# A change to a kernel

A Trainium2 kernel in Tile for eight cores. Each change is traced through the code before it is run; then its result is given, and at the end why.

## The inputs

From the reference program:

~~~python
D_MODEL = 2048
BATCH = 1
SEQ = 512
DEPTH = 2
N_EVEN = (DEPTH + 1) // 2
N_ODD = DEPTH // 2
W_A = D_MODEL // 2
W_B = D_MODEL // 2
HEAD_DIM = 64
CONV_A = 3
CONV_B = 31
W_C = D_MODEL
POOL_WINDOWS = (2, 4, 8, 16)
N_POOL_GROUPS = len(POOL_WINDOWS)
G_C = W_C // N_POOL_GROUPS
EVEN_IN = 4 * W_A + 3 * W_B
ODD_IN = 2 * W_C
EPS = 1e-6
kernel_name = "hybrid_shortconv_conformer_pool_sandwich"
_drawn_inputs = setup_float32
def setup_float32(seed: int = 0) -> dict:
    key = jax.random.key(0)
    ks = jax.random.split(key, 24)
    f32 = jnp.float32
    def nrm(k, shape, scale):
        return jax.random.normal(k, shape, f32) * scale
    def gain(k, shape):
        return 1.0 + 0.05 * jax.random.normal(k, shape, f32)
    return {
        "x": jax.random.normal(ks[0], (BATCH, SEQ, D_MODEL), f32),
        "e_norm_pre": gain(ks[1], (N_EVEN, D_MODEL)),
        "e_norm_post": gain(ks[2], (N_EVEN, D_MODEL)),
        "e_w_in": nrm(ks[3], (N_EVEN, D_MODEL, EVEN_IN), D_MODEL ** -0.5),
        "e_a_conv": nrm(ks[4], (N_EVEN, CONV_A, W_A), CONV_A ** -0.5),
        "e_b_conv": nrm(ks[5], (N_EVEN, CONV_B, W_B), CONV_B ** -0.5),
        "e_b_conv_bias": nrm(ks[6], (N_EVEN, W_B), 0.02),
        "e_b_ln_g": gain(ks[7], (N_EVEN, W_B)),
        "e_b_ln_b": nrm(ks[8], (N_EVEN, W_B), 0.02),
        "e_w_out": nrm(ks[9], (N_EVEN, W_A + W_B, D_MODEL), (W_A + W_B) ** -0.5),
        "o_norm_pre": gain(ks[10], (N_ODD, D_MODEL)),
        "o_norm_post": gain(ks[11], (N_ODD, D_MODEL)),
        "o_w_in": nrm(ks[12], (N_ODD, D_MODEL, ODD_IN), D_MODEL ** -0.5),
        "o_c_w": nrm(ks[13], (N_ODD, N_POOL_GROUPS, G_C, G_C), G_C ** -0.5),
        "o_c_b": nrm(ks[14], (N_ODD, N_POOL_GROUPS, G_C), 0.02),
        "o_c_scale": gain(ks[15], (N_ODD, W_C)),
        "o_w_out": nrm(ks[16], (N_ODD, W_C, D_MODEL), W_C ** -0.5),
    }
def setup_float32(seed=0):
    import zlib
    import numpy as np
    out = dict(_drawn_inputs(seed))
    spreads = {}
    factors = {'e_b_conv_bias': 3.101, 'e_b_ln_b': 6.75}
    for name, (base, spread) in spreads.items():
        noise = np.random.default_rng([zlib.crc32(name.encode()), seed]).standard_normal(out[name].shape)
        drawn = base * np.exp(spread * noise) if base else spread * noise
        out[name] = __import__('jax').numpy.asarray(drawn.astype(out[name].dtype))
    for name, factor in factors.items():
        out[name] = (out[name] * factor).astype(out[name].dtype)
    return out
def setup_inputs():
    return {k: jnp.asarray(v).astype(jnp.bfloat16) for k, v in setup_float32(0).items()}
~~~

## The kernel

This version passes the check below. Lines that stand in the diff are not repeated here, as marked.

~~~python
import contextlib
from concourse import mybir
import concourse.bass as bass
AF = mybir.ActivationFunctionType
ALU = mybir.AluOpType
AX = mybir.AxisListType
ALL = ("core_a", "core_b", "hbm")
EPS = 1e-6
D = 2048
WB = 1024
def input_shard_spec():
    return {
        "e_norm_post": (None, ALL),
        "e_a_conv": (None, None, ALL),
        "e_b_conv": (None, None, ALL),
        "e_b_conv_bias": (None, ALL),
        "e_b_ln_g": (None, ALL),
        "e_b_ln_b": (None, ALL),
        "e_w_out": (None, None, ALL),
        "o_norm_pre": (None, ALL),
        "o_norm_post": (None, ALL),
        "o_c_w": (None, ("core_a", "core_b"), None, "hbm"),
        "o_c_b": (None, ("core_a", "core_b"), "hbm"),
        "o_c_scale": (None, ALL),
        "o_w_out": (None, None, ALL),
    }
def kernel(tc, ins, outs):
    nc = tc.nc
    bf = mybir.dt.bfloat16
    f32 = mybir.dt.float32
    i32 = mybir.dt.int32
    x, out = ins["x"], outs[0]
# ... lines 33 to 52 stand in the diff
        wo1 = P.tile([128, 16, 256], bf, name="wo1")
# ... lines 54 to 105 stand in the diff
            ("cb", ins["o_c_b"][0, 0].rearrange("(k p) -> k p", p=128)),
            ("cs", ins["o_c_scale"][0].rearrange("(k p) -> k p", p=128)),
# ... lines 108 to 117 stand in the diff
        nc.vector.memset(ones[:], 1.0)
        nc.vector.memset(mhalf[:], -0.5)
        nc.gpsimd.affine_select(
            out=ident[:], in_=ones[:], pattern=[[-1, 128]], compare_op=ALU.is_equal,
            fill=0.0, base=0, channel_multiplier=1,
        )
        wtab = P.tile([128, 8], f32, name="wtab")
# ... lines 125 to 173 stand in the diff
                    out=dgB[j][:], in0=ident[:], scalar1=col("bconv", j), scalar2=0.5, op0=ALU.mult, op1=ALU.mult
                )
            for j in range(3):
# ... lines 177 to 218 stand in the diff
                nc.tensor.matmul(
# ... lines 220 to 226 stand in the diff
        def lnstat(h, sq):
            pst = PM.tile([128, 512], f32, name="pm")
            for tt in range(2):
                sl = slice(tt * 128, tt * 128 + 128)
                nc.tensor.matmul(pst[:, tt : tt + 1], lhsT=cbt[h][:, sl], rhs=ones[:, 0:1], start=True, stop=True)
                nc.tensor.matmul(pst[:, 2 + tt : 3 + tt], lhsT=sq[:, sl], rhs=ones[:, 0:1], start=True, stop=True)
            st = W.tile([128, 4], f32, name="lst")
            nc.vector.tensor_copy(st[:], pst[:, 0:4])
            return st
        def lnsend(h, st):
            cc.remote_dma_broadcast_einops(lnr[h][:], st[:], remote_sem=sem(), repeat="R p f -> S p R f")
            cc.wait_inc(S[-1], 16, acquire=[lnr[h][:]])
        def sum8(dst, src):
            nc.vector.tensor_reduce(out=dst, in_=src.rearrange("p r f -> p f r"), axis=AX.X, op=ALU.add)
        def lnscal(h):
            sm = W.tile([128, 4], f32, name="lsm")
            sum8(sm[:], lnr[h][:])
            mu = W.tile([128, 2], f32, name="lmu")
            nc.vector.tensor_scalar(out=mu[:], in0=sm[:, 0:2], scalar1=1.0 / WB, scalar2=None, op0=ALU.mult)
            ex = W.tile([128, 2], f32, name="lex")
            nc.vector.tensor_scalar(
                out=ex[:], in0=sm[:, 2:4], scalar1=1.0 / WB, scalar2=EPS, op0=ALU.mult, op1=ALU.add
            )
            m2 = W.tile([128, 2], f32, name="lm2")
            nc.vector.tensor_tensor(out=m2[:], in0=mu[:], in1=mu[:], op=ALU.mult)
            var = W.tile([128, 2], f32, name="lvar")
            nc.vector.tensor_tensor(out=var[:], in0=ex[:], in1=m2[:], op=ALU.subtract)
            nc.vector.tensor_scalar(out=var[:], in0=var[:], scalar1=EPS, scalar2=None, op0=ALU.max)
            a = W.tile([128, 2], f32, name="la")
            pw(a[:], var[:])
            b = W.tile([128, 2], f32, name="lb")
# ... lines 258 to 264 stand in the diff
                        out=dg[:, i, tt], in0=ident[:], scalar1=s[:, tt : tt + 1], scalar2=None, op0=ALU.mult
                    )
            return dg
        def lnapply(h, dg, sbz):
            pb = PM.tile([128, 512], f32, name="pm")
            for i in range(2):
                nc.tensor.matmul(
# ... lines 272 to 424 stand in the diff
                nc.vector.scalar_tensor_tensor(
                    out=b[:, :, lo:272], in0=a[:, :, lo - d : 272 - d], scalar=win[:, 2 + j : 3 + j],
                    in1=a[:, :, lo:272], op0=ALU.mult, op1=ALU.add,
                )
# ... lines 429 to 435 stand in the diff
            cc.remote_dma_broadcast_einops(pl[h][:], pd[:], remote_sem=sem(), repeat="R p c f -> S p R c f")
# ... lines 437 to 549 stand in the diff
~~~

## The check

Each version is built for the chip and then run in the instruction-level simulator with its race detector on. The run must end, and the outputs must be finite and agree with the reference within bounds. A version can fail by a data race, a semaphore race, a deadlock, NaN or inf, wrong values, a read of memory that it has not written, or a refusal by the build. The simulator fills memory that was never written with NaN and refuses most reads of bytes that still belong to an earlier tile. Tile gives a tile its slot at its first write; tiles of one tag take their slots in the order in which the code first writes them, while other ready work may be reordered; a deadlock over slots is found when the kernel is built. The race detector takes semaphore waits and drains, with what follows from them, as order. Queue order serves between TensorE's matmuls and transposes, except in the row-tile case below; on another engine it does not order a compute instruction's write after an earlier compute instruction's read, whatever the distance. It also counts as data races, when nothing orders them, two engines on one PSUM bank and 32-partition quadrant, reads included; two matmuls from different row tiles of one tiling mode into one bank and quadrant; and two Pool instructions in which different Q7 cores both read or both write the same 16 partitions, the cores being counted from each operand's start partition. A wait on an engine's compute instruction covers its earlier compute instructions. Most reads of SBUF or PSUM bytes last written under another tensor's name are refused, padding included.

## Change 1, to the kernel above

~~~diff
--- before.py
+++ after.py
@@ -33,20 +33,19 @@
     pid = nc.partition_id()
     PSUM = bass.MemoryType.PSUM
     PE = mybir.EngineType.PE
+    SYNC = mybir.DependencyInfo(mybir.DependencyClass.Sync, mybir.DependencyReason.DATA)
+    def after(inst, other):
+        tc.add_manual_dep(inst.ins, other.ins.name, SYNC, reason="pace")
     with (
         tc.tile_pool(name="sb", bufs=1) as P,
         tc.tile_pool(name="wk", bufs=2) as W,
-        contextlib.ExitStack() as early_stack,
-        contextlib.ExitStack() as late_stack,
         tc.tile_pool(name="pacc", bufs=4, space=PSUM) as PA,
         tc.tile_pool(name="ptr", bufs=2, space=PSUM) as PT,
         tc.tile_pool(name="pms", bufs=2, space=PSUM) as PM,
     ):
-        E = early_stack.enter_context(tc.tile_pool(name="early", bufs=1))
-        L = None
-        xs = [E.tile([128, 2048], bf, name=f"xs{t}") for t in range(4)]
-        hT = [E.tile([128, 16, 256], bf, name=f"hT{h}") for h in range(2)]
-        w0 = [E.tile([128, 16, 128], bf, name=f"w0_{b}") for b in range(7)]
+        xt = P.tile([64, 2048], bf, name="xt")
+        hT = [P.tile([128, 8, 16, 32], bf, name=f"hT{h}") for h in range(2)]
+        w0 = [P.tile([128, 16, 128], bf, name=f"w0_{b}") for b in range(7)]
         wo0 = P.tile([128, 16, 256], bf, name="wo0")
         w1 = [P.tile([128, 16, 256], bf, name=f"w1_{b}") for b in range(2)]
         cw = P.tile([128, 4, 256], bf, name="cw")
@@ -54,52 +53,39 @@
         xo = P.tile([128, 4, 256], bf, name="xo")
         gp0 = P.tile([128, 256], bf, name="gp0")
         gp1 = P.tile([128, 256], bf, name="gp1")
-        prm = E.tile([128, 128], bf, name="prm")
+        g0r = P.tile([16, 128], bf, name="g0r")
+        prm = P.tile([64, 128], bf, name="prm")
         uA = [P.tile([128, 8, 256], bf, name=f"uA{h}") for h in range(2)]
         uB = [P.tile([128, 8, 256], bf, name=f"uB{h}") for h in range(2)]
-        h1 = [P.tile([128, 8, 2, 256], bf, name=f"h1_{h}") for h in range(2)]
+        h1 = [P.tile([128, 2, 8, 2, 128], bf, name=f"h1_{h}") for h in range(2)]
         pl = [P.tile([128, 8, 2, 256], bf, name=f"pl{h}") for h in range(2)]
-        u1 = [P.tile([128, 8, 2, 256], bf, name=f"u1_{h}") for h in range(2)]
-        orx = pl
+        u1 = [
+            hT[q // 2].rearrange("p r k t -> p (r k t)").rearrange("p (q r c t) -> p q r c t", q=2, r=8, c=2)[:, q % 2]
+            for q in range(4)
+        ]
+        orx = [pl[q // 2].rearrange("p r c f -> p (r c f)").rearrange("p (q r f) -> p q r f", q=2, r=8)[:, q % 2] for q in range(4)]
         lnr = [P.tile([128, 8, 4], f32, name=f"lnr{h}") for h in range(2)]
-        ysr = [P.tile([128, 8, 6], f32, name=f"ysr{h}") for h in range(2)]
-        zsr = [P.tile([128, 8, 2], f32, name=f"zsr{h}") for h in range(2)]
+        ysr = [P.tile([128, 8, 4], f32, name=f"ysr{q}") for q in range(4)]
+        zsr = [P.tile([128, 8, 1], f32, name=f"zsr{q}") for q in range(4)]
         xv = x[0].rearrange("(t p) d -> p t d", p=128)
         wv = ins["e_w_in"][0].rearrange("(k p) (b n) -> p k b n", p=128, b=7)
         AX_, AB_, AC_, AZ_, BV_, BG_, BZ_ = range(7)
-        nc.sync.dma_start(out=xs[0][:], in_=xv[:, 0])
-        nc.sync.dma_start(out=xs[1][:], in_=xv[:, 1])
-        def load_w0(b, ks):
-            for k0 in range(0, 16, ks):
-                nc.sync.dma_start(
-                    out=w0[b][:, k0 : k0 + ks],
-                    in_=wv[:, k0 : k0 + ks, b, bass.ds(pid * 128, 128)],
-                )
-        for k0 in range(0, 16, 8):
-            for b in (BG_, BV_):
-                nc.sync.dma_start(
-                    out=w0[b][:, k0 : k0 + 8],
-                    in_=wv[:, k0 : k0 + 8, b, bass.ds(pid * 128, 128)],
-                )
-        nc.sync.dma_start(out=xs[2][:], in_=xv[:, 2])
-        nc.sync.dma_start(out=xs[3][:], in_=xv[:, 3])
-        for b in (AZ_, AX_, AC_, AB_, BZ_):
-            load_w0(b, 16)
-        nc.sync.dma_start(out=xo[:], in_=xv[:, :, bass.ds(pid * 256, 256)])
-        nc.sync.dma_start(out=wo0[:], in_=ins["e_w_out"][0].rearrange("(k p) n -> p k n", p=128))
-        w1v = ins["o_w_in"][0].rearrange("(k p) (b n) -> p k b n", p=128, b=2)
-        for b in range(2):
-            nc.sync.dma_start(out=w1[b][:], in_=w1v[:, :, b, bass.ds(pid * 256, 256)])
-        nc.sync.dma_start(out=cw[:], in_=ins["o_c_w"][0, 0].rearrange("(k p) n -> p k n", p=128))
-        nc.sync.dma_start(out=wo1[:], in_=ins["o_w_out"][0].rearrange("(k p) n -> p k n", p=128))
+        dma = nc.sync.dma_start
+        dma(out=xt[0:32], in_=x[0][bass.ds(pid * 32, 32), :])
+        dma(out=xt[32:64], in_=x[0][bass.ds(pid * 32 + 256, 32), :])
+        dma(out=g0r[:], in_=ins["e_norm_pre"][0].rearrange("(k p) -> k p", p=128))
+        def load_w0(b, k0, k1):
+            return dma(out=w0[b][:, k0:k1], in_=wv[:, k0:k1, b, bass.ds(pid * 128, 128)])
+        load_w0(BG_, 0, 8)
+        load_w0(BG_, 8, 16)
+        held = [load_w0(BV_, 0, 8)]
         rows = {}
         nrow = 0
         nc.vector.memset(prm[:], 0.0)
         for name, ap in (
-            ("g0", ins["e_norm_pre"][0].rearrange("(k p) -> k p", p=128)),
-            ("aconv", ins["e_a_conv"][0]),
             ("bconv", ins["e_b_conv"][0]),
             ("bbias", ins["e_b_conv_bias"][:, :]),
+            ("aconv", ins["e_a_conv"][0]),
             ("lng", ins["e_b_ln_g"][:, :]),
             ("lnb", ins["e_b_ln_b"][:, :]),
             ("g1", ins["o_norm_pre"][0].rearrange("(k p) -> k p", p=128)),
@@ -108,10 +94,30 @@
         ):
             n = ap.shape[0]
             rows[name] = nrow
-            nc.gpsimd.dma_start(out=prm[nrow : nrow + n, :], in_=ap)
+            dma(out=prm[nrow : nrow + n, :], in_=ap)
             nrow += n
-        nc.gpsimd.dma_start(out=gp0[:], in_=ins["e_norm_post"][0].partition_broadcast(128))
-        nc.gpsimd.dma_start(out=gp1[:], in_=ins["o_norm_post"][0].partition_broadcast(128))
+        gate = load_w0(BV_, 8, 16)
+        paced = [gate]
+        for b in (AX_, AC_, AZ_, AB_, BZ_):
+            paced.append(load_w0(b, 0, 16))
+        paced.append(dma(out=xo[:], in_=xv[:, :, bass.ds(pid * 256, 256)]))
+        dma(out=gp0[:], in_=ins["e_norm_post"][0].partition_broadcast(128))
+        dma(out=gp1[:], in_=ins["o_norm_post"][0].partition_broadcast(128))
+        wo0v = ins["e_w_out"][0].rearrange("(k p) n -> p k n", p=128)
+        w1v = ins["o_w_in"][0].rearrange("(k p) (b n) -> p k b n", p=128, b=2)
+        wo1v = ins["o_w_out"][0].rearrange("(k p) n -> p k n", p=128)
+        for k0 in (8, 0):
+            paced.append(dma(out=wo0[:, k0 : k0 + 8], in_=wo0v[:, k0 : k0 + 8]))
+        for b in range(2):
+            for k0 in (0, 8):
+                paced.append(
+                    dma(out=w1[b][:, k0 : k0 + 8], in_=w1v[:, k0 : k0 + 8, b, bass.ds(pid * 256, 256)])
+                )
+        paced.append(dma(out=cw[:], in_=ins["o_c_w"][0, 0].rearrange("(k p) n -> p k n", p=128)))
+        for k0 in (0, 8):
+            paced.append(dma(out=wo1[:, k0 : k0 + 8], in_=wo1v[:, k0 : k0 + 8]))
+        for i in range(2, len(paced)):
+            after(paced[i], paced[i - 2])
         ident = P.tile([128, 128], bf, name="ident")
         ones = P.tile([128, 128], bf, name="ones")
         mhalf = P.tile([128, 2], f32, name="mhalf")
@@ -125,49 +131,70 @@
         for g in range(4):
             nc.vector.memset(wtab[:, 2 * g : 2 * g + 2], float(2 << g))
         win = P.tile([128, 5], f32, name="win")
-        nc.vector.tensor_copy(win[:, 0:1], wtab[:, bass.ds(pid, 1)])
-        nc.vector.reciprocal(win[:, 1:2], win[:, 0:1])
-        for j in range(3):
-            nc.vector.tensor_scalar(
-                out=win[:, 2 + j : 3 + j], in0=win[:, 0:1], scalar1=float(4 << j), scalar2=None, op0=ALU.is_ge
-            )
         posr = P.tile([128, 15], f32, name="posr")
         for s in range(15):
             nc.vector.memset(posr[:, s : s + 1], 1.0 / (s + 1))
         corr = P.tile([128, 15], f32, name="corr")
-        nc.vector.tensor_scalar(
-            out=corr[:], in0=posr[:], scalar1=win[:, 0:1], scalar2=1.0, op0=ALU.mult, op1=ALU.max
-        )
+        def window():
+            nc.vector.tensor_copy(win[:, 0:1], wtab[:, bass.ds(pid, 1)])
+            nc.vector.reciprocal(win[:, 1:2], win[:, 0:1])
+            for j in range(3):
+                nc.vector.tensor_scalar(
+                    out=win[:, 2 + j : 3 + j], in0=win[:, 0:1], scalar1=float(4 << j), scalar2=None, op0=ALU.is_ge
+                )
+            nc.vector.tensor_scalar(
+                out=corr[:], in0=posr[:], scalar1=win[:, 0:1], scalar2=1.0, op0=ALU.mult, op1=ALU.max
+            )
         def pw(dst, src):
-            nc.gpsimd.tensor_tensor(out=dst, in0=src, in1=mhalf[:, 0 : src.shape[1]], op=ALU.pow)
-        ssq = P.tile([128, 4], f32, name="ssq")
-        dr = [E.tile([128, 128], bf, name=f"dr{t}") for t in range(4)]
-        def xnorm(t):
-            junk = E.tile([128, 2048], bf, name="junk")
-            if t % 2 == 0:
-                nc.scalar.activation(junk[:], xs[t][:], AF.Square, accum_out=ssq[:, t : t + 1])
-            else:
-                nc.vector.tensor_tensor_reduce(
-                    out=junk[:], in0=xs[t][:], in1=xs[t][:], op0=ALU.mult, op1=ALU.add,
-                    scale=1.0, scalar=0.0, accum_out=ssq[:, t : t + 1],
-                )
-            ms = W.tile([128, 1], f32, name="ms")
-            nc.vector.tensor_scalar(
-                out=ms[:], in0=ssq[:, t : t + 1], scalar1=1.0 / D, scalar2=EPS, op0=ALU.mult, op1=ALU.add
-            )
-            r = W.tile([128, 1], f32, name="r0")
+            nc.gpsimd.tensor_tensor(out=dst, in0=src, in1=mhalf[0 : src.shape[0], 0 : src.shape[1]], op=ALU.pow)
+        g0c = P.tile([128, 16], f32, name="g0c")
+        hx = [P.tile([128, 16, 32], bf, name=f"hx{h}") for h in range(2)]
+        def xnorm():
+            pp = PM.tile([128, 512], f32, name="pm")
+            nc.tensor.matmul(pp[:, 0:16], lhsT=g0r[:], rhs=ident[0:16, 0:16], start=True, stop=True)
+            nc.vector.tensor_copy(g0c[:], pp[:, 0:16])
+            ss = P.tile([64, 2], f32, name="ss")
+            junk = P.tile([64, 2, 1024], bf, name="junk")
+            nc.scalar.activation(junk[:, 0], xt[:, 0:1024], AF.Square, scale=D ** -0.5, accum_out=ss[:, 0:1])
+            nc.vector.tensor_tensor_reduce(
+                out=junk[:, 1], in0=xt[:, 1024:2048], in1=xt[:, 1024:2048], op0=ALU.mult, op1=ALU.add,
+                scale=1.0 / D, scalar=0.0, accum_out=ss[:, 1:2],
+            )
+            ms = P.tile([64, 1], f32, name="ms")
+            nc.vector.scalar_tensor_tensor(
+                out=ms[:], in0=ss[:, 0:1], scalar=EPS, in1=ss[:, 1:2], op0=ALU.add, op1=ALU.add
+            )
+            r = P.tile([64, 1], f32, name="r0")
             pw(r[:], ms[:])
-            nc.vector.tensor_scalar(out=dr[t][:], in0=ident[:], scalar1=r[:, 0:1], scalar2=None, op0=ALU.mult)
-        pc = P.tile([128, 128], f32, name="pc")
+            dr = P.tile([64, 64], bf, name="dr")
+            nc.vector.tensor_scalar(out=dr[:], in0=ident[0:64, 0:64], scalar1=r[:, 0:1], scalar2=None, op0=ALU.mult)
+            ps = [PT.tile([128, 8, 64], f32, name="pT") for _ in range(2)]
+            for k in range(16):
+                nc.tensor.matmul(
+                    ps[k // 8][:, k % 8], lhsT=xt[:, k * 128 : k * 128 + 128], rhs=dr[:], start=True, stop=True
+                )
+            for h in range(2):
+                for i in range(2):
+                    last = nc.vector.tensor_tensor(
+                        out=hx[h][:, 8 * i : 8 * i + 8], in0=ps[i][:, :, 32 * h : 32 * h + 32],
+                        in1=g0c[:, 8 * i : 8 * i + 8].unsqueeze(2).to_broadcast([128, 8, 32]), op=ALU.mult,
+                    )
+                cc.remote_dma_broadcast_einops(
+                    hT[h][:].rearrange("p r k t -> p r (k t)"), hx[h][:].rearrange("p k t -> p (k t)"),
+                    remote_sem=sem(), repeat="R p f -> S p R f",
+                )
+                cc.wait_inc(S[-1], 16, acquire=[hT[h][:]])
+            after(gate, last)
+        pc = P.tile([128, 64], f32, name="pc")
         def params():
-            pp = PT.tile([128, 512], f32, name="pT")
-            nc.tensor.matmul(pp[:, 0:128], lhsT=prm[:], rhs=ident[:], start=True, stop=True)
-            nc.scalar.copy(pc[:], pp[:, 0:128])
+            pp = PM.tile([128, 512], f32, name="pm")
+            nc.tensor.matmul(pp[:, 0:64], lhsT=prm[:], rhs=ident[0:64, 0:64], start=True, stop=True)
+            nc.scalar.copy(pc[:], pp[:, 0:64])
         def col(name, i=0):
             c = rows[name] + i
             return pc[:, c : c + 1]
-        dgB = [E.tile([128, 128], bf, name=f"dgB{j}") for j in range(31)]
-        dgA = [E.tile([128, 128], bf, name=f"dgA{j}") for j in range(3)]
+        dgB = [P.tile([128, 128], bf, name=f"dgB{j}") for j in range(31)]
+        dgA = [P.tile([128, 128], bf, name=f"dgA{j}") for j in range(3)]
         def diags():
             for j in range(31):
                 nc.vector.tensor_scalar(
@@ -177,42 +204,25 @@
                 nc.vector.tensor_scalar(
                     out=dgA[j][:], in0=ident[:], scalar1=col("aconv", j), scalar2=None, op0=ALU.mult
                 )
-        glu = E.tile([128, 30 + 512], bf, name="glu")
-        acx = E.tile([128, 2 + 512], bf, name="acx")
+        yst = [P.tile([128, 4], f32, name=f"yst{q}") for q in range(4)]
+        def xstat():
+            for q in range(4):
+                jk = W.tile([128, 256], bf, name="jk")
+                nc.scalar.activation(jk[:], xo[:, q], AF.Square, scale=D ** -0.5, accum_out=yst[q][:, 3:4])
+        glu = P.tile([128, 30 + 512], bf, name="glu")
+        acx = P.tile([128, 2 + 512], bf, name="acx")
         nc.vector.memset(glu[:, 0:30], 0.0)
         nc.vector.memset(acx[:, 0:2], 0.0)
-        def trans(h, k):
-            tp = PT.tile([128, 512], f32, name="pT")
-            for tt in range(2):
-                nc.tensor.matmul(
-                    tp[:, tt * 128 : tt * 128 + 128], lhsT=xs[2 * h + tt][:, k * 128 : k * 128 + 128],
-                    rhs=dr[2 * h + tt][:], start=True, stop=True,
-                )
-            if k % 2 == 0:
-                nc.scalar.mul(hT[h][:, k], tp[:, 0:256], col("g0", k))
-            else:
-                nc.vector.tensor_scalar(
-                    out=hT[h][:, k], in0=tp[:, 0:256], scalar1=col("g0", k), scalar2=None, op0=ALU.mult
-                )
-        def tgv(h):
-            pg = PA.tile([128, 512], f32, name="acc")
-            pv = PA.tile([128, 512], f32, name="acc")
-            for k in range(18):
-                if k < 16:
-                    trans(h, k)
-                if k >= 2:
-                    kk = k - 2
-                    for pt, b in ((pg, BG_), (pv, BV_)):
-                        nc.tensor.matmul(
-                            pt[:, 0:256], lhsT=w0[b][:, kk], rhs=hT[h][:, kk], start=(kk == 0), stop=(kk == 15)
-                        )
-            th = E.tile([128, 256], bf, name="th", bufs=2)
+        def gv(h):
+            pg = mm0(h, BG_)
+            th = P.tile([128, 256], bf, name=f"th{h}")
             nc.scalar.activation(th[:], pg[:, 0:256], AF.Tanh, scale=0.5)
+            pv = mm0(h, BV_)
             nc.vector.scalar_tensor_tensor(
                 out=glu[:, 30 + 256 * h : 286 + 256 * h], in0=th[:], scalar=1.0, in1=pv[:, 0:256],
                 op0=ALU.add, op1=ALU.mult,
             )
-        cbt = [E.tile([128, 256], bf, name=f"cb{h}") for h in range(2)]
+        cbt = [P.tile([128, 256], bf, name=f"cb{h}") for h in range(2)]
         def convB(h):
             ps = PA.tile([128, 512], f32, name="acc")
             for j in range(31):
@@ -220,7 +230,7 @@
                     ps[:, 0:256], lhsT=dgB[j][:], rhs=glu[:, 256 * h + j : 256 * h + j + 256],
                     start=(j == 0), stop=(j == 30),
                 )
-            sq = E.tile([128, 256], bf, name="sq", bufs=2)
+            sq = P.tile([128, 256], bf, name="sq", bufs=2)
             nc.scalar.activation(cbt[h][:], ps[:, 0:256], AF.Identity, bias=col("bbias"))
             nc.scalar.activation(sq[:], ps[:, 0:256], AF.Square, bias=col("bbias"))
             return sq
@@ -258,7 +268,7 @@
             nc.vector.scalar_tensor_tensor(
                 out=b[:], in0=mu[:], scalar=-1.0, in1=a[:], op0=ALU.mult, op1=ALU.mult
             )
-            dg = E.tile([128, 2, 2, 128], bf, name="ldg", bufs=2)
+            dg = P.tile([128, 2, 2, 128], bf, name="ldg", bufs=2)
             for tt in range(2):
                 for i, s in enumerate((a, b)):
                     nc.vector.tensor_scalar(
@@ -272,153 +282,143 @@
                     pb[:, i * 256 : i * 256 + 256], lhsT=ones[:], rhs=dg[:, i].rearrange("p t f -> p (t f)"),
                     start=True, stop=True,
                 )
-            t1 = E.tile([128, 256], f32, name="lt1", bufs=2)
+            t1 = P.tile([128, 256], f32, name="lt1", bufs=2)
             nc.vector.tensor_tensor(out=t1[:], in0=cbt[h][:], in1=pb[:, 0:256], op=ALU.mult)
             nc.vector.tensor_tensor(out=t1[:], in0=t1[:], in1=pb[:, 256:512], op=ALU.add)
-            sy = E.tile([128, 256], bf, name="lsy", bufs=2)
+            sy = P.tile([128, 256], bf, name="lsy", bufs=2)
             nc.scalar.activation(sy[:], t1[:], AF.Silu, scale=col("lng"), bias=col("lnb"))
-            ub = E.tile([128, 256], bf, name="ub", bufs=2)
+            ub = P.tile([128, 256], bf, name="ub", bufs=2)
             nc.vector.tensor_tensor(out=ub[:], in0=sy[:], in1=sbz[:], op=ALU.mult)
             cc.remote_dma_broadcast_einops(uB[h][:], ub[:], remote_sem=sem(), repeat="R p f -> S p R f")
             cc.wait_inc(S[-1], 16, acquire=[uB[h][:]])
         def mm0(h, b):
             ps = PA.tile([128, 512], f32, name="acc")
             for k in range(16):
-                nc.tensor.matmul(ps[:, 0:256], lhsT=w0[b][:, k], rhs=hT[h][:, k], start=(k == 0), stop=(k == 15))
+                nc.tensor.matmul(
+                    ps[:, 0:256].rearrange("p (r t) -> p r t", r=8), lhsT=w0[b][:, k], rhs=hT[h][:, :, k],
+                    start=(k == 0), stop=(k == 15),
+                )
             return ps
         def silu_of(ps, name):
-            t = E.tile([128, 256], bf, name=name, bufs=2)
+            t = P.tile([128, 256], bf, name=name, bufs=2)
             nc.scalar.activation(t[:], ps[:, 0:256], AF.Silu)
             return t
-        def aside(h):
-            paz = mm0(h, AZ_)
-            saz = silu_of(paz, "saz")
-            pax = mm0(h, AX_)
-            axs = E.tile([128, 256], bf, name="axs", bufs=2)
-            nc.scalar.copy(axs[:], pax[:, 0:256])
-            pac = mm0(h, AC_)
+        saz = {}
+        axs = {}
+        def ax(h):
+            ps = mm0(h, AX_)
+            axs[h] = P.tile([128, 256], bf, name="axs", bufs=2)
+            nc.scalar.copy(axs[h][:], ps[:, 0:256])
+        def ac(h):
+            ps = mm0(h, AC_)
             nc.vector.tensor_tensor(
-                out=acx[:, 2 + 256 * h : 258 + 256 * h], in0=pac[:, 0:256], in1=axs[:], op=ALU.mult
-            )
-            pab = mm0(h, AB_)
-            abz = E.tile([128, 256], bf, name="abz", bufs=2)
-            nc.vector.tensor_tensor(out=abz[:], in0=pab[:, 0:256], in1=saz[:], op=ALU.mult)
-            ps = PA.tile([128, 512], f32, name="acc")
+                out=acx[:, 2 + 256 * h : 258 + 256 * h], in0=ps[:, 0:256], in1=axs[h][:], op=ALU.mult
+            )
+        def az(h):
+            saz[h] = silu_of(mm0(h, AZ_), "saz")
+        def ab(h):
+            pca = PA.tile([128, 512], f32, name="acc")
             for j in range(3):
                 nc.tensor.matmul(
-                    ps[:, 0:256], lhsT=dgA[j][:], rhs=acx[:, 256 * h + j : 256 * h + j + 256],
+                    pca[:, 0:256], lhsT=dgA[j][:], rhs=acx[:, 256 * h + j : 256 * h + j + 256],
                     start=(j == 0), stop=(j == 2),
                 )
-            ua = E.tile([128, 256], bf, name="ua", bufs=2)
-            nc.vector.tensor_tensor(out=ua[:], in0=ps[:, 0:256], in1=abz[:], op=ALU.mult)
+            cz = P.tile([128, 256], bf, name="cz", bufs=2)
+            nc.vector.tensor_tensor(out=cz[:], in0=pca[:, 0:256], in1=saz[h][:], op=ALU.mult)
+            ps = mm0(h, AB_)
+            ua = P.tile([128, 256], bf, name="ua", bufs=2)
+            nc.vector.tensor_tensor(out=ua[:], in0=ps[:, 0:256], in1=cz[:], op=ALU.mult)
             cc.remote_dma_broadcast_einops(uA[h][:], ua[:], remote_sem=sem(), repeat="R p f -> S p R f")
             cc.wait_inc(S[-1], 16, acquire=[uA[h][:]])
         def bz(h):
             return silu_of(mm0(h, BZ_), "sbz")
         ygt = {}
-        def l0out(h):
+        def l0out(q, a_first=False):
+            h, tt = q // 2, q % 2
             ps = PA.tile([128, 512], f32, name="acc")
-            for tt in range(2):
-                for i in range(16):
-                    k = (8 + i) % 16
-                    src = uB[h][:, i] if i < 8 else uA[h][:, i - 8]
-                    nc.tensor.matmul(
-                        ps[:, tt * 256 : tt * 256 + 256], lhsT=src[:, tt * 128 : tt * 128 + 128], rhs=wo0[:, k],
-                        start=(i == 0), stop=(i == 15),
-                    )
-            yg = P.tile([128, 2, 256], bf, name=f"yg{h}")
-            ygt[h] = yg
-            st = W.tile([128, 2, 3], f32, name="yst")
-            for tt in range(2):
-                pst = ps[:, tt * 256 : tt * 256 + 256]
-                jk = W.tile([128, 256], bf, name="jk")
-                nc.scalar.activation(jk[:], pst, AF.Square, accum_out=st[:, tt, 0:1])
-                nc.vector.tensor_tensor(out=yg[:, tt], in0=pst, in1=gp0[:], op=ALU.mult)
-                jk2 = W.tile([128, 256], bf, name="jk2")
-                nc.vector.tensor_tensor_reduce(
-                    out=jk2[:], in0=yg[:, tt], in1=xo[:, 2 * h + tt], op0=ALU.mult, op1=ALU.add,
-                    scale=1.0, scalar=0.0, accum_out=st[:, tt, 1:2],
-                )
-                jk3 = W.tile([128, 256], bf, name="jk3")
-                nc.scalar.activation(jk3[:], yg[:, tt], AF.Square, accum_out=st[:, tt, 2:3])
-            cc.remote_dma_broadcast_einops(
-                ysr[h][:], st[:].rearrange("p t f -> p (t f)"), remote_sem=sem(), repeat="R p f -> S p R f"
-            )
-            cc.wait_inc(S[-1], 16, acquire=[ysr[h][:]])
-        x1 = []
-        late = {}
-        def open_late():
-            nonlocal L
-            early_stack.close()
-            L = late_stack.enter_context(tc.tile_pool(name="late", bufs=1, reuse_waits="tile"))
-            x1.extend(L.tile([128, 2, 256], f32, name=f"x1_{h}") for h in range(2))
-            late["vb"] = L.tile([128, 2, 16 + 512], f32, name="vb")
-            nc.vector.memset(late["vb"][:, :, 0:16], 0.0)
-            late["own"] = L.tile([128, 2, 2, 256], bf, name="own")
-        def h1scal(h):
-            sm = W.tile([128, 2, 3], f32, name="ysm")
-            sum8(sm[:].rearrange("p t f -> p (t f)"), ysr[h][:])
-            ms = W.tile([128, 2], f32, name="yms")
+            order = list(range(16)) if a_first else list(range(8, 16)) + list(range(8))
+            for i, k in enumerate(order):
+                src = uA[h][:, k] if k < 8 else uB[h][:, k - 8]
+                nc.tensor.matmul(
+                    ps[:, 0:256], lhsT=src[:, tt * 128 : tt * 128 + 128], rhs=wo0[:, k],
+                    start=(i == 0), stop=(i == 15),
+                )
+            yg = P.tile([128, 256], bf, name=f"yg{q}")
+            ygt[q] = yg
+            st = yst[q]
+            jk = W.tile([128, 256], bf, name="jk")
+            nc.vector.tensor_tensor(out=yg[:], in0=ps[:, 0:256], in1=gp0[:], op=ALU.mult)
+            nc.scalar.activation(jk[:], ps[:, 0:256], AF.Square, scale=D ** -0.5, accum_out=st[:, 0:1])
+            jk2 = W.tile([128, 256], bf, name="jk2")
+            nc.vector.tensor_tensor_reduce(
+                out=jk2[:], in0=yg[:], in1=xo[:, q], op0=ALU.mult, op1=ALU.add,
+                scale=2.0 / D, scalar=0.0, accum_out=st[:, 1:2],
+            )
+            jk3 = W.tile([128, 256], bf, name="jk3")
+            nc.scalar.activation(jk3[:], yg[:], AF.Square, scale=D ** -0.5, accum_out=st[:, 2:3])
+            cc.remote_dma_broadcast_einops(ysr[q][:], st[:], remote_sem=sem(), repeat="R p f -> S p R f")
+            cc.wait_inc(S[-1], 16, acquire=[ysr[q][:]])
+        x1 = [P.tile([128, 256], f32, name=f"x1_{q}") for q in range(4)]
+        vb = P.tile([128, 2, 16 + 512], f32, name="vb")
+        nc.vector.memset(vb[:, :, 0:16], 0.0)
+        own = P.tile([128, 2, 2, 256], bf, name="own")
+        def h1make(q):
+            h, qq = q // 2, q % 2
+            yg = ygt[q]
+            sm = W.tile([128, 4], f32, name="ysm")
+            sum8(sm[:], ysr[q][:])
+            ms = W.tile([128, 1], f32, name="yms")
+            nc.vector.tensor_scalar(out=ms[:], in0=sm[:, 0:1], scalar1=EPS, scalar2=None, op0=ALU.add)
+            r1 = W.tile([128, 1], f32, name="yr1")
+            pw(r1[:], ms[:])
+            a = W.tile([128, 1], f32, name="ya")
+            nc.vector.scalar_tensor_tensor(
+                out=a[:], in0=sm[:, 2:3], scalar=r1[:, 0:1], in1=sm[:, 1:2], op0=ALU.mult, op1=ALU.add
+            )
+            b = W.tile([128, 1], f32, name="yb")
+            nc.vector.scalar_tensor_tensor(
+                out=b[:], in0=a[:], scalar=r1[:, 0:1], in1=sm[:, 3:4], op0=ALU.mult, op1=ALU.add
+            )
+            nc.vector.tensor_scalar(out=b[:], in0=b[:], scalar1=0.0, scalar2=EPS, op0=ALU.max, op1=ALU.add)
+            r2 = W.tile([128, 1], f32, name="yr2")
+            pw(r2[:], b[:])
+            dg = W.tile([128, 2, 128], bf, name="ydg")
+            nc.scalar.mul(dg[:, 0], ident[:], r2[:, 0:1])
             nc.vector.tensor_scalar(
-                out=ms[:], in0=sm[:, :, 0], scalar1=1.0 / D, scalar2=EPS, op0=ALU.mult, op1=ALU.add
-            )
-            r1 = W.tile([128, 2], f32, name="yr1")
-            pw(r1[:], ms[:])
-            a = W.tile([128, 2], f32, name="ya")
-            nc.vector.tensor_tensor(out=a[:], in0=sm[:, :, 2], in1=r1[:], op=ALU.mult)
-            nc.vector.scalar_tensor_tensor(
-                out=a[:], in0=sm[:, :, 1], scalar=2.0, in1=a[:], op0=ALU.mult, op1=ALU.add
-            )
-            nc.vector.tensor_tensor(out=a[:], in0=a[:], in1=r1[:], op=ALU.mult)
-            nc.vector.tensor_tensor(out=a[:], in0=a[:], in1=ssq[:, 2 * h : 2 * h + 2], op=ALU.add)
-            nc.vector.tensor_scalar(out=a[:], in0=a[:], scalar1=0.0, scalar2=1.0 / D, op0=ALU.max, op1=ALU.mult)
-            nc.vector.tensor_scalar(out=a[:], in0=a[:], scalar1=EPS, scalar2=None, op0=ALU.add)
-            r2 = W.tile([128, 2], f32, name="yr2")
-            pw(r2[:], a[:])
-            r12 = W.tile([128, 2], f32, name="yr12")
-            nc.vector.tensor_tensor(out=r12[:], in0=r1[:], in1=r2[:], op=ALU.mult)
-            dg = W.tile([128, 2, 2, 128], bf, name="ydg")
-            for tt in range(2):
-                for i, s in enumerate((r2, r12)):
-                    nc.vector.tensor_scalar(
-                        out=dg[:, i, tt], in0=ident[:], scalar1=s[:, tt : tt + 1], scalar2=None, op0=ALU.mult
-                    )
-            return dg, r1
-        def h1make(h, dg, r1):
-            ps = PM.tile([128, 512], f32, name="pm")
-            yg = ygt[h]
+                out=dg[:, 1], in0=ident[:], scalar1=r1[:, 0:1], scalar2=r2[:, 0:1], op0=ALU.mult, op1=ALU.mult
+            )
+            ps = PT.tile([128, 8, 64], f32, name="pT").rearrange("p a b -> p (a b)")
             for c in range(2):
-                for tt in range(2):
-                    o = ps[:, c * 256 + tt * 128 : c * 256 + tt * 128 + 128]
-                    cs = slice(c * 128, c * 128 + 128)
-                    nc.tensor.matmul(o, lhsT=xo[:, 2 * h + tt, cs], rhs=dg[:, 0, tt], start=True, stop=False)
-                    nc.tensor.matmul(o, lhsT=yg[:, tt, cs], rhs=dg[:, 1, tt], start=False, stop=True)
-            hs = W.tile([128, 2, 256], bf, name="hs")
-            nc.scalar.mul(hs[:, 0], ps[:, 0:256], col("g1", 0))
-            nc.vector.tensor_scalar(out=hs[:, 1], in0=ps[:, 256:512], scalar1=col("g1", 1), scalar2=None, op0=ALU.mult)
-            cc.remote_dma_broadcast_einops(h1[h][:], hs[:], remote_sem=sem(), repeat="R p c f -> S p R c f")
-            cc.wait_inc(S[-1], 16, acquire=[h1[h][:]])
-            for tt in range(2):
-                nc.vector.scalar_tensor_tensor(
-                    out=x1[h][:, tt], in0=yg[:, tt], scalar=r1[:, tt : tt + 1], in1=xo[:, 2 * h + tt],
-                    op0=ALU.mult, op1=ALU.add,
-                )
-        def mm1(h, b, c):
-            ps = PA.tile([128, 512], f32, name="acc")
+                o = ps[:, c * 128 : c * 128 + 128]
+                cs = slice(c * 128, c * 128 + 128)
+                nc.tensor.matmul(o, lhsT=xo[:, q, cs], rhs=dg[:, 0], start=True, stop=False)
+                nc.tensor.matmul(o, lhsT=yg[:, cs], rhs=dg[:, 1], start=False, stop=True)
+            hs = W.tile([128, 2, 128], bf, name="hs")
+            nc.scalar.mul(hs[:, 0], ps[:, 0:128], col("g1", 0))
+            nc.vector.tensor_scalar(out=hs[:, 1], in0=ps[:, 128:256], scalar1=col("g1", 1), scalar2=None, op0=ALU.mult)
+            cc.remote_dma_broadcast_einops(h1[h][:, qq], hs[:], remote_sem=sem(), repeat="R p c f -> S p R c f")
+            cc.wait_inc(S[-1], 16, acquire=[h1[h][:, qq]])
+            nc.vector.scalar_tensor_tensor(
+                out=x1[q][:], in0=yg[:], scalar=r1[:, 0:1], in1=xo[:, q], op0=ALU.mult, op1=ALU.add
+            )
+        def mm1(h, b, c, qs, o):
+            n = len(qs)
             for k in range(16):
                 nc.tensor.matmul(
-                    ps[:, 0:256], lhsT=w1[b][:, k, c * 128 : c * 128 + 128], rhs=h1[h][:, k // 2, k % 2],
-                    start=(k == 0), stop=(k == 15),
-                )
-            return ps
-        def vside(h):
-            vb = late["vb"]
+                    o.rearrange("p (q t) -> p q t", q=n), lhsT=w1[b][:, k, c * 128 : c * 128 + 128],
+                    rhs=h1[h][:, qs[0] : qs[0] + n, k // 2, k % 2], start=(k == 0), stop=(k == 15),
+                )
+        def vmm(h, qs):
+            n = 128 * len(qs)
+            lo = 16 + 256 * h + 128 * qs[0]
             for c in range(2):
-                ps = mm1(h, 0, c)
-                nc.scalar.copy(vb[:, c, 16 + 256 * h : 272 + 256 * h], ps[:, 0:256])
+                ps = PA.tile([128, 512], f32, name="acc")
+                mm1(h, 0, c, qs, ps[:, 0:n])
+                nc.scalar.copy(vb[:, c, lo : lo + n], ps[:, 0:n])
+        def pool(h):
             v = lambda lo, n: vb[:, :, 16 + 256 * h + lo : 16 + 256 * h + lo + n]
-            s = L.tile([128, 2, 272], f32, name="s2", bufs=1)
-            q = L.tile([128, 2, 272], f32, name="s4", bufs=1)
+            s = P.tile([128, 2, 272], f32, name="s2")
+            q = P.tile([128, 2, 272], f32, name="s4")
             nc.vector.tensor_tensor(out=s[:, :, 2:272], in0=v(-14, 270), in1=v(-15, 270), op=ALU.add)
             for j, (a, b, lo) in enumerate(((s, q, 4), (q, s, 8), (s, q, 16))):
                 d = 2 << j
@@ -429,7 +429,7 @@
             if h == 0:
                 for c in range(2):
                     nc.vector.tensor_tensor(out=q[:, c, 16:31], in0=q[:, c, 16:31], in1=corr[:], op=ALU.mult)
-            pd = L.tile([128, 2, 256], bf, name="pd", bufs=2)
+            pd = P.tile([128, 2, 256], bf, name="pd", bufs=2)
             nc.vector.scalar_tensor_tensor(
                 out=pd[:], in0=q[:, :, 16:272], scalar=win[:, 1:2], in1=v(0, 256), op0=ALU.mult, op1=ALU.subtract
             )
@@ -437,113 +437,126 @@
             cc.wait_inc(S[-1], 16, acquire=[pl[h][:]])
         zst = {}
         def zside(h):
-            zs = L.tile([128, 2, 256], bf, name=f"zs{h}")
+            zs = P.tile([128, 2, 256], bf, name=f"zs{h}")
             zst[h] = zs
             for c in range(2):
-                ps = mm1(h, 1, c)
+                ps = PA.tile([128, 512], f32, name="acc")
+                mm1(h, 1, c, (0, 1), ps[:, 0:256])
                 nc.scalar.activation(zs[:, c], ps[:, 0:256], AF.Silu)
                 nc.vector.tensor_scalar(
                     out=zs[:, c], in0=zs[:, c], scalar1=col("cs", c), scalar2=None, op0=ALU.mult
                 )
-        def gmm(h):
-            own = late["own"]
+        def gown(h):
             nc.vector.tensor_copy(
                 own[:].rearrange("p r c f -> p (r c f)"),
                 pl[h][:].rearrange("p r c f -> p (r c f)")[:, bass.ds((pid // 2) * 1024, 1024)],
             )
-            us = L.tile([128, 2, 256], bf, name="us", bufs=2)
+        def gmm(q):
+            h, qq = q // 2, q % 2
+            sl = slice(qq * 128, qq * 128 + 128)
+            us = P.tile([128, 2, 128], bf, name="us", bufs=2)
+            ps = PM.tile([128, 512], f32, name="pm")
             for c in range(2):
-                ps = PM.tile([128, 512], f32, name="pm")
+                o = ps[:, c * 128 : c * 128 + 128]
                 for k in range(4):
                     nc.tensor.matmul(
-                        ps[:, 0:256], lhsT=cw[:, k, c * 128 : c * 128 + 128], rhs=own[:, k // 2, k % 2],
+                        o, lhsT=cw[:, k, c * 128 : c * 128 + 128], rhs=own[:, k // 2, k % 2, sl],
                         start=(k == 0), stop=(k == 3),
                     )
                 nc.vector.scalar_tensor_tensor(
-                    out=us[:, c], in0=ps[:, 0:256], scalar=col("cb", c), in1=zst[h][:, c], op0=ALU.add, op1=ALU.mult
-                )
-            cc.remote_dma_broadcast_einops(u1[h][:], us[:], remote_sem=sem(), repeat="R p c f -> S p R c f")
-            cc.wait_inc(S[-1], 16, acquire=[u1[h][:]])
-        def l1out(h):
+                    out=us[:, c], in0=o, scalar=col("cb", c), in1=zst[h][:, c, sl], op0=ALU.add, op1=ALU.mult
+                )
+            cc.remote_dma_broadcast_einops(u1[q][:], us[:], remote_sem=sem(), repeat="R p c f -> S p R c f")
+            cc.wait_inc(S[-1], 16, acquire=[u1[q][:]])
+        def l1out(q):
             ps = PA.tile([128, 512], f32, name="acc")
-            st = W.tile([128, 2], f32, name="zst")
-            yg = L.tile([128, 2, 256], f32, name="y1g", bufs=2)
-            for tt in range(2):
-                pst = ps[:, tt * 256 : tt * 256 + 256]
-                for k in range(16):
-                    nc.tensor.matmul(
-                        pst, lhsT=u1[h][:, k // 2, k % 2, tt * 128 : tt * 128 + 128], rhs=wo1[:, k],
-                        start=(k == 0), stop=(k == 15),
-                    )
-            for tt in range(2):
-                pst = ps[:, tt * 256 : tt * 256 + 256]
-                jk = W.tile([128, 256], bf, name="jk")
-                nc.scalar.activation(jk[:], pst, AF.Square, accum_out=st[:, tt : tt + 1])
-                nc.vector.tensor_tensor(out=yg[:, tt], in0=pst, in1=gp1[:], op=ALU.mult)
-            cc.remote_dma_broadcast_einops(zsr[h][:], st[:], remote_sem=sem(), repeat="R p f -> S p R f")
-            cc.wait_inc(S[-1], 16, acquire=[zsr[h][:]])
-            sm = W.tile([128, 2], f32, name="zsm")
-            sum8(sm[:], zsr[h][:])
-            nc.vector.tensor_scalar(out=sm[:], in0=sm[:], scalar1=1.0 / D, scalar2=EPS, op0=ALU.mult, op1=ALU.add)
-            r = W.tile([128, 2], f32, name="zr")
+            st = W.tile([128, 1], f32, name="zst")
+            yg = P.tile([128, 256], f32, name="y1g", bufs=2)
+            for k in range(16):
+                nc.tensor.matmul(
+                    ps[:, 0:256], lhsT=u1[q][:, k // 2, k % 2], rhs=wo1[:, k], start=(k == 0), stop=(k == 15)
+                )
+            jk = W.tile([128, 256], bf, name="jk")
+            nc.scalar.activation(jk[:], ps[:, 0:256], AF.Square, scale=D ** -0.5, accum_out=st[:, 0:1])
+            nc.vector.tensor_tensor(out=yg[:], in0=ps[:, 0:256], in1=gp1[:], op=ALU.mult)
+            cc.remote_dma_broadcast_einops(zsr[q][:], st[:], remote_sem=sem(), repeat="R p f -> S p R f")
+            cc.wait_inc(S[-1], 16, acquire=[zsr[q][:]])
+            return yg
+        def l1fin(q, yg):
+            sm = W.tile([128, 1], f32, name="zsm")
+            sum8(sm[:], zsr[q][:])
+            nc.vector.tensor_scalar(out=sm[:], in0=sm[:], scalar1=EPS, scalar2=None, op0=ALU.add)
+            r = W.tile([128, 1], f32, name="zr")
             pw(r[:], sm[:])
-            o = L.tile([128, 2, 256], bf, name="o", bufs=2)
-            for tt in range(2):
-                nc.vector.scalar_tensor_tensor(
-                    out=o[:, tt], in0=yg[:, tt], scalar=r[:, tt : tt + 1], in1=x1[h][:, tt], op0=ALU.mult, op1=ALU.add
-                )
-            cc.remote_dma_broadcast_einops(orx[h][:], o[:], remote_sem=sem(), repeat="R p c f -> S p R c f")
-            cc.wait_inc(S[-1], 16, acquire=[orx[h][:]])
-            for tt in range(2):
-                lo = h * 256 + tt * 128
-                nc.sync.dma_start(
-                    out=out[0, lo : lo + 128, :].rearrange("p (r f) -> p r f", r=8), in_=orx[h][:, :, tt]
-                )
+            o = P.tile([128, 256], bf, name="o", bufs=2)
+            nc.vector.scalar_tensor_tensor(
+                out=o[:], in0=yg[:], scalar=r[:, 0:1], in1=x1[q][:], op0=ALU.mult, op1=ALU.add
+            )
+            cc.remote_dma_broadcast_einops(orx[q][:], o[:], remote_sem=sem(), repeat="R p f -> S p R f")
+            cc.wait_inc(S[-1], 16, acquire=[orx[q][:]])
+            dma(out=out[0, q * 128 : q * 128 + 128, :].rearrange("p (r f) -> p r f", r=8), in_=orx[q][:])
         S = []
         with tc.collective(
             replica_groups=[list(range(8))],
-            shared_outs=[t[:] for g in (uA, uB, h1, pl, u1, lnr, ysr, zsr) for t in g],
-            sems=18,
+            shared_outs=[t[:] for g in (hT, uA, uB, h1, pl, lnr, ysr, zsr) for t in g],
+            sems=30,
         ) as cc:
             pool_sems = list(cc.sems)
             def sem():
                 S.append(pool_sems[len(S)])
                 return S[-1]
             with tc.manual_schedule(engines={PE}):
+                xnorm()
                 params()
-                xnorm(0)
-                xnorm(1)
-                tgv(0)
                 diags()
-                xnorm(2)
-                xnorm(3)
-                tgv(1)
-                sq0 = convB(0)
-                st0 = lnstat(0, sq0)
-                lnsend(0, st0)
+                gv(0)
+                sq = convB(0)
+                lnsend(0, lnstat(0, sq))
+                ax(0)
+                window()
+                gv(1)
                 dg0 = lnscal(0)
+                ac(0)
+                az(0)
+                ab(0)
                 sbz0 = bz(0)
-                aside(0)
                 lnapply(0, dg0, sbz0)
-                sq1 = convB(1)
-                st1 = lnstat(1, sq1)
-                lnsend(1, st1)
+                ax(1)
+                ac(1)
+                sq = convB(1)
+                lnsend(1, lnstat(1, sq))
+                xstat()
+                l0out(0)
+                l0out(1)
                 dg1 = lnscal(1)
+                az(1)
+                ab(1)
+                h1make(0)
+                h1make(1)
                 sbz1 = bz(1)
-                l0out(0)
-                aside(1)
                 lnapply(1, dg1, sbz1)
-                open_late()
-                dgh, r1 = h1scal(0)
-                h1make(0, dgh, r1)
-                vside(0)
-                l0out(1)
+                vmm(0, (0, 1))
+                pool(0)
+                l0out(2, True)
+                l0out(3, True)
                 zside(0)
+                h1make(2)
+                gown(0)
                 gmm(0)
-                dgh, r1 = h1scal(1)
-                h1make(1, dgh, r1)
-                vside(1)
-                l1out(0)
+                h1make(3)
+                gmm(1)
+                vmm(1, (0,))
+                vmm(1, (1,))
+                pool(1)
                 zside(1)
-                gmm(1)
-                l1out(1)
+                gown(1)
+                gmm(2)
+                gmm(3)
+                yg = l1out(0)
+                l1fin(0, yg)
+                yg = l1out(1)
+                l1fin(1, yg)
+                yg = l1out(2)
+                l1fin(2, yg)
+                yg = l1out(3)
+                l1fin(3, yg)
~~~

### Trace

1. The hunks, in order.
- Pools: `early` and `late` vanish and their tiles move to `P`. `after` is new. `xt`, `hT` `[128, 8, 16, 32]`, `g0r`, `prm` `[64, 128]`, `h1`, `ysr` and `zsr` change shape. `u1` becomes views of `hT`, and `orx` becomes halves of `pl`.
- Loads: all go through `nc.sync`, and `paced` adds manual edges.
- `window` is a function, and `pw` slices `mhalf` by partition.
- `xnorm` handles 64 tokens per core and broadcasts `hx` into `hT`. `params` uses 64 rows.
- `gv`, `ax`, `ac`, `az` and `ab` replace `tgv` and `aside`. `xstat` is new.
- `l0out`, `h1make`, `gmm`, `l1out` and `l1fin` work on quarters q = 0..3.
- `sems=30`, `hT` joins `shared_outs`, and the call order changes.

2. Semaphores. `sem()` is called for hT 2, lnr 2, uA 2, uB 2, ysr 4, h1 4, pl 2, u1 4, zsr 4 and orx 4. The total is 30, equal to `sems=30`. Each broadcast takes a fresh semaphore followed by `cc.wait_inc(S[-1], 16, ...)`, so no two waits share one.

3. Space. Large tiles in bytes per partition: `xt` 4096, `hT` 16384, `w0` 28672, `wo0`, `w1`, `cw`, `wo1` 34816, `xo` and `gp` 3072, `uA` and `uB` 16384, `h1` and `pl` 32768, `dgB` and `dgA` 8704, `junk` 4096, `hx` 2048, `x1`, `vb`, `own` 10368, `s2` and `s4` 4352. With the smaller tiles `P` is near 195,100, and `W` adds about 6,200. The Trainium skill's SBUF page gives about 208 KiB usable, 212,992 bytes, which leaves over 11 KB. PSUM is 4 + 2 + 2 banks; `[128, 8, 64]` f32 is 2048 bytes, one bank. Both fit.

4. Is the token layout right? `xt[0:32]` holds tokens pid*32.., and `xt[32:64]` holds 256 + pid*32... `hx[h]` takes columns `32 * h : 32 * h + 32`, so `hT[h]` slot r holds token 256h + 32r + t. `mm0` reads `hT[h][:, :, k]`, 8 by 32, into `(r t)`, giving 256 columns in token order. k = 0 lands in `ps[0][:, 0]`, k = 9 in `ps[1][:, 1]`, k = 15 in `ps[1][:, 7]`. `g0c[:, k]` is the transpose of `g0r` row k. The layout agrees.

5. Legality in `xnorm`. `lhsT=xt[...]` is 64 by 128 and `rhs=dr` 64 by 64; `g0r` is 16 rows against `ident[0:16, 0:16]`. All start at partition 0, so no second row tile at another start meets a bank. Each matmul is its own group with `start=True`; a later one clears bits, not data, and nothing accumulates across them. The vector product takes one PSUM input.

6. Parameters. Rows are bconv 31, bbias 1, aconv 3, lng 1, lnb 1, g1 2, cb 2, cs 2, in all 43 of 64. The memset writes the rest, so the matmul reads no unwritten row. `g0` is gone from `prm`, and every new-side use reads `g0c`.

7. Can a peer's `u1` overwrite `hT` while it is still read? `u1[0]` and `u1[1]` cover `hT[0]`. Its readers are `gv(0)`, `ax(0)`, `ac(0)`, `az(0)`, `ab(0)` and last `bz(0)`, in PE order. `sbz0` feeds `ub`, which goes out as `uB[0]`; every core's `l0out(0)` needs all eight. Then come `ysr[0]`, `h1[0]`, `pl[0]` and `gmm(0)`, which sends `u1[0]`. So every core's last `hT[0]` read precedes every send. For `hT[1]` the last reader is `bz(1)`, then `uB[1]`, `l0out(2)`, `h1make(2)`, `vmm(1, ...)`, `pl[1]` and `gmm(2)`. Closed by `in1=sbz[:]` in `lnapply`.

8. Are the view bytes right? 8*16*32 = 4096 = 2*8*2*128. `u1[q][:, k // 2, k % 2]` is 128 by 128, and the two quarters of a tile are disjoint, so reading `u1[0]` while `u1[1]` lands touches other bytes. The tensor stays `hT`, and the remote write precedes the read through `acquire=[u1[q][:]]`.

9. `orx` over `pl`. `pl[0]` is read by `gown(0)` alone, into `own`; `gmm(0)` reads `own` and sends `u1[0]`; `l1out(0)` needs all eight, and `l1fin(0)` needs all `zsr[0]` before sending `orx[0]`. `orx[1]` comes later still. For `orx[2]` the same runs through `gown(1)` and `gmm(2)`. No read remains open.

10. Sums. `yst` columns are Σy²/D, 2Σ(yg·x)/D, Σyg²/D and, from `xstat`, Σx²/D. Squares carry `scale=D ** -0.5`, which the activation squares to 1/D. `a = sm2*r1 + sm1` and `b = a*r1 + sm3` give mean x1². `xstat` runs before `l0out(0)` in program order, so column 3 is written before `st[:]` is sent. `l1fin` adds only EPS, since 1/D is already inside.

11. Halves and padding. `convB(0)` reads glu 0..285, written by the memset and `gv(0)`. `convB(1)` reads 256..541, after `gv(1)`. `ab(1)` reads acx 256..513, after `ac(1)`. `vmm(1, (1,))` writes vb from 16 + 256 + 128 = 400 to 528, and `pool(1)` follows both parts.

12. PSUM sharing. In `l0out` Scalar and Vector both read one `acc` bank; in `h1make` they read different columns of one `pT` bank; in `gmm` PE writes c = 1 while Vector reads c = 0. Each pair lies within one tile, where accesses by two engines to a bank are serialized. In `gmm` group c = 0 has ended before c = 1 clears bits, so no sum is lost.

13. Do the manual edges close a cycle? `after(paced[i], paced[i - 2])` runs forward only. `after(gate, last)` makes the load of `w0[BV_][:, 8:16]` wait on the last `hx` product, traced later. That product needs `xt`, `g0r`, `ident`, `pw` and the `xnorm` matmuls, none of which needs `gate` or later loads. The first user of the gated bytes is `gv(0)`'s second `mm0`, behind `xnorm` on PE. The graph is acyclic. Whether the scheduler accepts an edge to a later-traced instruction inside the collective is not shown.

14. Slots. `jk` is first written by `xstat` four times, then `l0out`, with consumers that never wait on a later tile. `saz`, `axs`, `ldg`, `sbz` hold at most two live tiles for `bufs=2`. `acc` goes in PE order; in `ab`, `pca` is written and then `ps`, two of four. `own`, with one slot, is refilled by `gown(1)` after `gmm(1)`. Nothing holds a slot across its own successor.

15. Weighing. No certain fault was met. The riskiest new access is the remote `u1` write into `hT`, closed by the chain through `uB` and `pl`. The residual doubt is the backward-pointing `gate` edge, which would show as a deadlock at build. The forecast is a pass.

Verdict before the run: it passes the check (chance of passing: 77 in 100).

### Result

The version passed the check.

## Why change 1 passed

A near version was refused by the build:

~~~text
ValueError: Not enough space for pool "sb" with 222.71875 kb per partition, max_allocated=0 in MemoryType.SB. There was 207.8740234375 kb per partition left
Pool allocated at kernel.py:49
~~~

From that version to this one:

~~~diff
--- before.py
+++ after.py
@@ -60,6 +60,9 @@
         h1 = [P.tile([128, 2, 8, 2, 128], bf, name=f"h1_{h}") for h in range(2)]
         pl = [P.tile([128, 8, 2, 256], bf, name=f"pl{h}") for h in range(2)]
-        u1 = [P.tile([128, 8, 2, 128], bf, name=f"u1_{q}") for q in range(4)]
-        orx = [P.tile([128, 8, 256], bf, name=f"orx{q}") for q in range(4)]
+        u1 = [
+            hT[q // 2].rearrange("p r k t -> p (r k t)").rearrange("p (q r c t) -> p q r c t", q=2, r=8, c=2)[:, q % 2]
+            for q in range(4)
+        ]
+        orx = [pl[q // 2].rearrange("p r c f -> p (r c f)").rearrange("p (q r f) -> p q r f", q=2, r=8)[:, q % 2] for q in range(4)]
         lnr = [P.tile([128, 8, 4], f32, name=f"lnr{h}") for h in range(2)]
         ysr = [P.tile([128, 8, 4], f32, name=f"ysr{q}") for q in range(4)]
@@ -496,5 +499,5 @@
         with tc.collective(
             replica_groups=[list(range(8))],
-            shared_outs=[t[:] for g in (hT, uA, uB, h1, pl, u1, lnr, ysr, zsr, orx) for t in g],
+            shared_outs=[t[:] for g in (hT, uA, uB, h1, pl, lnr, ysr, zsr) for t in g],
             sems=30,
         ) as cc:
~~~

Space is the tightest place. Moving the `early` and `late` tiles into `P` makes them all take space at once, and the near version also gave `u1` and `orx` tiles of their own. Each `[128, 8, 2, 128]` or `[128, 8, 256]` bf16 tile takes 4096 bytes per partition, so the eight take 32 KiB. The message asks 222.71875 kb of 207.8740234375. Viewing `hT` and `pl` instead leaves 190.71875 kb, and `W` adds about 6 KiB. The rule, from the message, is that the pool must fit in what is left.

The views stay safe by data flow. The last reader of `hT[0]` is `bz(0)`. Its result enters `ub` through `in1=sbz[:]`, and a core's `l0out(0)` reads `uB[0]` only after all eight pushes (`cc.wait_inc` itself holds no engine here; this core's later reads and writes of the acquired buffer wait). `ysr`, `h1`, `pl` and `gmm` follow before `u1[0]` is sent. For `hT[1]` the chain starts at `bz(1)` and `uB[1]`. `pl[0]` is read only by `gown(0)`, which precedes the `u1[0]`, `zsr[0]` and `orx[0]` sends. Dropping `u1` and `orx` from `shared_outs` follows, since `hT` and `pl` stand there. A chip run is not run.

The trace in hindsight. The forecast was right. Step 3 closes the space risk: its near 195,100 bytes compares with 195,296 from the message less 32 KiB, and its 6,200 for `W` recounts to about 6,208. Steps 7, 8 and 9 close the reuse of `hT` and `pl`, the other risk these lines bring. The 30 semaphores, 43 parameter rows and 4096 elements also recount. Step 1 has one slip that changes nothing: it lists `xt` and `g0r` among the tiles that change shape, but both are new. The result settles the one doubt left open in step 13: the builder accepts `after(gate, last)`, an edge to an instruction traced later, and finds no cycle.

To carry over. When pools with separate lifetimes are merged into one, add up its bytes per partition; where a receive buffer is then made a view of an older one, trace from every core's last read of the old data, through a broadcast all cores must contribute to, to the first remote write.
